# A change to a kernel

A Trainium2 kernel in Tile. Each change is traced through the code before it is run; then its result is given, and at the end why.

## The inputs

From the reference program:

~~~python
D_MODEL = 1024
BATCH = 1
SEQ = 256
DEPTH = 2
GRID_W = 64
CTX_LEN = 256
NORM_EPS = 1e-6
N_MOD = 6
D_RNN = 1024
LRU_HEADS = 16
LRU_BW = D_RNN // LRU_HEADS
LRU_C = 8.0
CONV_W = 4
CONV_LEFT = 2
RET_HEADS = 8
RET_DK = 64
RET_DV = 128
RET_CHUNK = 128
ATT_HEADS = 16
ATT_KV_HEADS = 4
ATT_HD = 64
ATT_WIN = 128
ATT_BLOCK = 128
ROPE_BASE = 10000.0
N_GROUPS = 4
EXPERTS_PER_GROUP = 8
N_EXPERTS = N_GROUPS * EXPERTS_PER_GROUP
TOP_K = 2
D_EXPERT = 512
MOE_BLOCK = 128
N_BRANCHES = 3
IN_SPLITS = (D_RNN, D_RNN, RET_HEADS * RET_DK, RET_HEADS * RET_DK, RET_HEADS * RET_DV,
             RET_HEADS * RET_DV, ATT_HEADS * ATT_HD, ATT_KV_HEADS * ATT_HD, ATT_KV_HEADS * ATT_HD,
             N_BRANCHES * D_MODEL)
D_IN = sum(IN_SPLITS)
CTX_STATE_PARTS = (0, 3, 4, 7, 8)
kernel_name = 'hybrid_lru_retention_swa_hmoe_dit'
~~~

The reference program's inputs, by name, type and shape:

~~~text
x: float32 [1, 256, 1024]
c: float32 [1, 1024]
ctx: float32 [1, 256, 1024]
c_ctx: float32 [1024]
w_mod: float32 [2, 1024, 6144]
b_mod: float32 [2, 6144]
norm1_g: float32 [2, 1024]
norm2_g: float32 [2, 1024]
w_in: float32 [2, 1024, 9728]
lru_conv_w: float32 [2, 4, 1024]
lru_conv_b: float32 [2, 1024]
lru_wa: float32 [2, 2, 16, 64, 64]
lru_ba: float32 [2, 2, 1024]
lru_wx: float32 [2, 2, 16, 64, 64]
lru_bx: float32 [2, 2, 1024]
lru_lambda: float32 [2, 2, 1024]
ret_lambda: float32 [2, 2, 8]
attn_sink: float32 [2, 16]
w_branch_a: float32 [2, 1024, 1024]
w_branch_b: float32 [2, 1024, 1024]
w_branch_c: float32 [2, 1024, 1024]
w_out: float32 [2, 1024, 1024]
router_group_w: float32 [2, 1024, 4]
router_group_b: float32 [2, 4]
router_expert_w: float32 [2, 1024, 32]
router_expert_b: float32 [2, 32]
expert_w_gate: float32 [2, 32, 1024, 512]
expert_w_up: float32 [2, 32, 1024, 512]
expert_w_down: float32 [2, 32, 512, 1024]
final_norm_g: float32 [1024]
~~~

## The kernel

This version passes the check below. Parts that the changes do not touch are left out, as marked.

~~~python
import collections
import math
from contextlib import ExitStack
import numpy as np
import concourse.bass as bass
import concourse.tile as tile
from concourse import mybir
from concourse._compat import with_exitstack
F32 = mybir.dt.float32
F32R = mybir.dt.float32r
I32 = mybir.dt.int32
AF = mybir.ActivationFunctionType
ALU = mybir.AluOpType
AX = mybir.AxisListType
P = 128
D = 1024
KT = D // P
SEG = 256
DEPTH = 2
EPS = 1e-6
D_IN = 9728
C_AX, C_AY, C_BQ, C_BK, C_BV, C_BG, C_CQ, C_CK, C_CV, C_GATE = (
    0, 1024, 2048, 2560, 3072, 4096, 5120, 6144, 6400, 6656)
NE = 32
DE = 512
CAP = 64
NEG = -1e30
RET_ORDER = [[[], [], [], [], ["k0", "q0", "v0", "g0", "v1", "g1", "k1", "q1", "v2", "g2", "v3", "g3"]],
             [["k0"], ["v0"], ["v1"], ["k1"], ["q0", "g0", "g1", "q1", "v2", "g2", "v3", "g3"]]]
RET_ORDER = [[[(s[0], int(s[1])) for s in part] for part in parts] for parts in RET_ORDER]
def _const_table():
    f32 = np.float32
    cols, at = [], {}
    def put(name, a):
        a = np.asarray(a, f32).reshape(P, -1)
        at[name] = (sum(c.shape[1] for c in cols), a.shape[1])
        cols.append(a)
    def inv(dim):
        return (f32(10000.0) ** (-(np.arange(0, dim, 2, dtype=f32) / f32(dim)))).astype(f32)
# ... lines 40 to 43 left out
    base = np.where((dd < 32)[:, None], row[None, :], col[None, :]).astype(f32)
    def rot(half):
        r = np.zeros((P, P), f32)
        for m in range(P):
            if m % (2 * half) < half:
                r[m + half, m] = -1.0
            else:
                r[m - half, m] = 1.0
        return r
# ... lines 53 to 70 left out
def body(ctx: ExitStack, tc: tile.TileContext, A, cst, at, out):
    nc = tc.nc
    sb = ctx.enter_context(tc.tile_pool(name="sb", bufs=1))
    psp = ctx.enter_context(tc.tile_pool(name="psp", bufs=8, space=bass.MemoryType.PSUM))
    BUFS = {"uT": 4, "yhl": 4, "y32": 2, "mg": 2, "raw": 2, "ws": 6, "dc": 1, "t4": 7, "t2": 11, "da": 1}
    SIZE = {"uT": 2048, "yhl": 2048, "y32": 2048, "mg": 2048, "raw": 2048, "ws": 1024, "dc": 2048, "t4": 1024,
            "t2": 512, "da": 640}
    cnt = [0]
    def T(tag, shape, dt=F32, name=None):
        cnt[0] += 1
        n = int(np.prod(shape[1:]))
        if tag in BUFS:
            assert n <= SIZE[tag], (tag, shape)
            return sb.tile(list(shape), dt, tag=tag, bufs=BUFS[tag], name=f"{name or tag}_{cnt[0]}",
                           padded_shape=[P, *shape[1:]] if shape[0] != P else None)
        return sb.tile(list(shape), dt, tag=tag, name=f"{name or tag}_{cnt[0]}")
    def S(shape, dt=F32, name="sm", bufs=2):
        cnt[0] += 1
        return sb.tile(list(shape), dt, tag=name, bufs=bufs, name=f"{name}_{cnt[0]}")
    def PS(shape, name="ps"):
        cnt[0] += 1
        return psp.tile(list(shape), F32, tag="ps", bufs=8, name=f"{name}_{cnt[0]}")
    act, dve, pool, pe = nc.scalar, nc.vector, nc.gpsimd, nc.tensor
    NCOL, NDR, NDA = cst.shape[1], at["cosa"][0], at["id"][0]
    cs = sb.tile([P, NCOL - NDA], F32, tag="cst", name="cst")
    nc.sync.dma_start(cs, cst[:, NDA:])
    dcs = {}
    def load_tables():
        dcs["r"] = T("dc", [P, NDR], name="dcr")
        nc.sync.dma_start(dcs["r"], cst[:, :NDR])
        dcs["a"] = T("da", [P, at["am"][0] - NDR], name="dca")
        nc.sync.dma_start(dcs["a"], cst[:, NDR:at["am"][0]])
    def load_mask():
        am = T("t2", [P, 2, P], name="am")
        nc.sync.dma_start(am, cst[:, at["am"][0]:NDA].rearrange("p (t n) -> p t n", t=2))
        dve.tensor_copy(amr, am)
    def C(name):
        o, n = at[name]
        if o >= NDA:
            return cs[:, o - NDA:o - NDA + n]
        return dcs["r"][:, o:o + n] if o < NDR else dcs["a"][:, o - NDR:o - NDR + n]
    amr = sb.tile([P, 2, P], F32R, tag="amr", name="amr")
    ident = C("id")
    identr = sb.tile([P, P], F32R, tag="identr", name="identr")
    dve.tensor_copy(identr, ident)
    ones = sb.tile([P, P], F32, tag="ones", name="ones")
    dve.memset(ones, 1.0)
    mhalf = sb.tile([P, 16], F32, tag="mhalf", name="mhalf")
    dve.memset(mhalf, -0.5)
    def rsqrt(dst, src, scale, n):
        pool.tensor_scalar(dst, src, scale, EPS, op0=ALU.mult, op1=ALU.add)
        pool.tensor_tensor(dst, dst, mhalf[:, :n].rearrange("p (a b) -> p a b", b=dst.shape[2])
                           if len(dst.shape) == 3 else mhalf[:, :n], op=ALU.pow)
    hd = tc.dram_tile([SEG, D], F32, name="h_dram")
    def src_rows(L, t):
        if L == 0:
            return A["ctx"][0, t * P:(t + 1) * P] if t < 2 else A["x"][0, (t - 2) * P:(t - 1) * P]
        return hd[(t - 2) * P:(t - 1) * P]
    class Dense:
        def __init__(self, seq):
            self.seq, self.at, self.raws, self.parts = seq, 0, {}, {}
        def load(self, upto):
            for i in range(len(self.raws), min(upto + 1, len(self.seq))):
                w2d, c0 = self.seq[i]
                self.raws[i] = T("raw", [P, 8, 256])
                nc.sync.dma_start(self.raws[i], w2d[:, c0:c0 + 256].rearrange("(k p) n -> p k n", p=P))
        def split(self, upto):
            for i in range(len(self.parts), min(upto + 1, len(self.seq))):
                self.load(i)
                raw, his, los = self.raws[i], [], []
                for kh in range(2):
                    hi = T("ws", [P, 4, 256], F32R, name="whi")
                    lo = T("ws", [P, 4, 256], F32R, name="wlo")
                    act.copy(hi, raw[:, 4 * kh:4 * kh + 4])
                    dve.tensor_sub(lo, raw[:, 4 * kh:4 * kh + 4], hi.bitcast(F32))
                    his.append(hi)
                    los.append(lo)
                self.parts[i] = his, los
        def ahead(self):
            self.load(self.at + 1)
            self.split(self.at)
        def step(self):
            i = self.at
            self.at += 1
            self.split(i)
            self.load(i + 2)
            self.split(i + 1)
            return self.parts[i]
        def T(self, x, n0, n1):
            xhi, xlo = x
            his, los = self.step()
            ps = [PS([P, n1 - n0], "pT") for _ in range(2)]
            for kh in range(2):
                for j in range(2):
                    for k in range(4):
                        kk = 4 * kh + k
                        wh, wl = his[kh][:, k, j * P:(j + 1) * P], los[kh][:, k, j * P:(j + 1) * P]
                        pe.matmul(ps[j], wh, xhi(kk)[:, n0:n1], start=kk == 0, stop=False)
                        pe.matmul(ps[j], wh, xlo(kk)[:, n0:n1], start=False, stop=False)
                        pe.matmul(ps[j], wl, xhi(kk)[:, n0:n1], start=False, stop=kk == 7)
                    tick()
            return ps
        def N(self, x, t0, t1):
            xhi, xlo = x
            his, los = self.step()
            res = []
            for b in range(t0 // 2, t1 // 2):
                ps = PS([P, 2, 256], "pN")
                for i in range(2):
                    t = 2 * b + i
                    for kk in range(8):
                        wh, wl = his[kk // 4][:, kk % 4], los[kk // 4][:, kk % 4]
                        xh, xl = xhi(kk)[:, t * P:(t + 1) * P], xlo(kk)[:, t * P:(t + 1) * P]
                        pe.matmul(ps[:, i], xh, wh, start=kk == 0, stop=False)
                        pe.matmul(ps[:, i], xh, wl, start=False, stop=False)
                        pe.matmul(ps[:, i], xl, wh, start=False, stop=kk == 7)
                    tick()
                res.append(ps)
            return res
    def dense_list(L):
# ... lines 191 to 196 left out
        def br(x, nm):
            return [s for dc in range(4) for s in ((w, C_GATE + D * x + 256 * dc), (A[nm][L], 256 * dc))]
        def cq(g):
            return [(w, C_CQ + 256 * g)]
# ... lines 201 to 205 left out
    sT = sb.tile([P, 8, 32], F32, tag="sT", name="sT")
# ... lines 207 to 215 left out
    for t in range(4):
        hs[t] = T("t4", [P, D], name="h0")
        nc.sync.dma_start(hs[t], src_rows(0, t))
    def load_mod(L, i, kq, tag):
        w = T(tag, [P, 2, D], name="wmod")
        nc.sync.dma_start(w, A["w_mod"][L, :, i * D:(i + 1) * D]
                          .rearrange("(p k) n -> p k n", k=8)[:, 2 * kq:2 * kq + 2])
        return w
    def load_bias(L, i):
        bt = T("t2", [P, SEG], name="bmod")
        pool.memset(bt, 0.0)
        for m in range(2):
            nc.sync.dma_start(bt[m::32, :], A["b_mod"][L, i * D:(i + 1) * D].rearrange("(g n) -> g n", g=4))
        return bt
    wmod, bmod = {}, {}
    rows, lam_all = [T("t2", [96, P], name="rows") for _ in range(DEPTH)], T("t2", [P, 64], name="lam")
    sinkb = sb.tile([P, 32], F32, tag="sinkb", name="sinkb")
    def load_small(n):
        if n == 2:
            for dst, nm in ((lam_all[:, 32:64], "ret_lambda"), (sinkb, "attn_sink")):
                nc.sync.dma_start(dst, bass.AP(tensor=A[nm].tensor, offset=A[nm].offset, ap=[[0, P], [1, 32]]))
            return
        L = 0 if n < 2 else 1
        for o, nr, nm in (((0, 8, "norm1_g"), (8, 32, "lru_conv_w"), (40, 8, "lru_conv_b")) if n == 0 else
                          ((48, 16, "lru_ba"), (64, 16, "lru_bx"), (80, 16, "lru_lambda")) if n == 1 else
                          ((0, 8, "norm1_g"), (8, 32, "lru_conv_w"), (40, 8, "lru_conv_b"), (48, 16, "lru_ba"),
                           (64, 16, "lru_bx"), (80, 16, "lru_lambda"))):
            src = A[nm][L] if len(A[nm].shape) == 2 else A[nm][L].rearrange("j d -> (j d)")
            nc.sync.dma_start(rows[L][o:o + nr, :], src.rearrange("(r c) -> r c", c=P))
    for n, tag in enumerate(["yhl"] * 4 + ["y32"] * 2 + ["mg"] * 2):
        wmod[1 - n // 4, n % 4] = load_mod(0, 1 - n // 4, n % 4, tag)
        if n in (0, 2):
# ... lines 248 to 250 left out
        if n == 5:
            dns[0].load(0)
    vec = []
    for L in range(DEPTH):
        ps = PS([P, 96])
        pe.transpose(ps, rows[L], ident[:96, :96])
        vt = sb.tile([P, 96], F32, tag=f"vec{L}", name=f"vec{L}")
# ... lines 258 to 261 left out
    sp = sb.tile([P, 64], F32, tag="sp", name="sp")
    if True:
        mx, ab, kf, r, e, w = (T("t2", [P, 64], name=f"spx{i}") for i in range(6))
        ki = T("t2", [P, 64], I32, name="spi")
        MAGIC = 12582912.0
# ... lines 267 to 288 left out
    spm = sb.tile([P, 2, 32], F32, tag="spm", name="spm")
    dve.tensor_scalar(spm[:, 0], sp[:, :32], -2.0, None, op0=ALU.mult)
    dve.tensor_scalar(spm[:, 1], sp[:, :32], -4.0, None, op0=ALU.mult)
    nsp = sb.tile([P, 32], F32, tag="nsp", name="nsp")
    dve.tensor_scalar(nsp, sp[:, 32:64], -1.0, None, op0=ALU.mult)
    mod_d = [[tc.dram_tile([2, D], F32, name=f"modd{L}_{i}") for i in range(6)] for L in range(DEPTH)]
    modT = [[None] * 6 for _ in range(DEPTH)]
    def mod_vec(L, i):
        ps = PS([P, SEG], "psmod")
        bt = bmod.pop(i, None) if L == 0 else None
        for kq in range(4):
            w = wmod.pop((i, kq), None) if L == 0 else None
            if w is None:
                w = load_mod(L, i, kq, "mg")
            for k in range(2):
                for g in range(4):
                    pe.matmul(ps[32 * g:32 * g + 32], sT[:, 2 * kq + k], w[:, k, g * SEG:(g + 1) * SEG],
                              start=(kq == 0 and k == 0), stop=(kq == 3 and k == 1), tile_position=(0, 32 * g))
            if kq == 2 and bt is None:
                bt = load_bias(L, i)
            yield
# ... lines 310 to 320 left out
        else:
            for m in range(2):
                nc.sync.dma_start(mod_d[L][i][m].rearrange("(g n) -> g n", g=4), mr[m::32, :])
        yield
    def bcast(dst, dram_row):
        nc.sync.dma_start(dst, bass.AP(tensor=dram_row.tensor, offset=dram_row.offset, ap=[[0, P], [1, D]]))
    soon, pend, fills, ticks, rate = collections.deque(), collections.deque(), [iter(())], [0], [1.0]
    def tick():
        ticks[0] += 1
        while soon:
            soon.popleft()()
        for _ in range(int(ticks[0] * rate[0]) - int((ticks[0] - 1) * rate[0])):
            if pend:
                pend.popleft()()
        if ticks[0] % 4:
            next(fills[0], None)
    def drain():
        while soon:
            soon.popleft()()
        while pend:
            pend.popleft()()
    def staged(units, step):
        rows = collections.defaultdict(list)
        for u, stages in enumerate(units):
            for off, order, fn in stages:
                rows[u * step + off].append((order, u, fn))
        return [[f for _, _, f in sorted(rows[n], key=lambda r: r[:2])] for n in range(min(rows), max(rows) + 1)]
    def push(rows):
        for fs in rows:
            pend.append(lambda fs=fs: [f() for f in fs])
    def split(dst_hi, dst_lo, src):
        act.copy(dst_hi, src)
        dve.tensor_sub(dst_lo, src, dst_hi.bitcast(F32))
# ... lines 354 to 356 left out
        def rest():
            pr = PS([P, SEG], "prot")
            pe.matmul(pr, C("rot" + kind), x[:, SEG:], start=True, stop=True)
            tmp = T("t2", [P, SEG], name="rtmp")
            dve.tensor_mul(tmp, pr, C("sin" + kind))
            dve.tensor_mul(x[:, SEG:], x[:, SEG:], C("cos" + kind))
            dve.tensor_add(x[:, SEG:], x[:, SEG:], tmp)
            if then:
                then(x)
        soon.append(rest)
        return x
    def rms_scale(x, junk):
        ss = S([P, 1], name="ss", bufs=4)
        act.activation(junk, x, AF.Square, accum_out=ss)
        rs = S([P, 1], name="rs", bufs=4)
        rsqrt(rs, ss, 1.0 / D, 1)
        return rs
    def norm1(L, hs):
        vt = vec[L]
        xs = {}
        xt = [T("uT", [P, 2, D], name="xn") for _ in range(2)]
        rs = {}
        for t in range(5):
# ... lines 380 to 388 left out
        for _ in range(2):
            hi.append(T("uT", [P, 4, 512], F32R, name="uhi"))
            lo.append(T("uT", [P, 4, 512], F32R, name="ulo"))
        us, early = {}, modT[L][0] is None
        pss = [PS([P, 4, P], "psu") for _ in range(8)]
# ... lines 394 to 416 left out
    def load_lru_w(L, c):
        wb = lru_w[L, c] = T("t4", [P, 2, 4, P], name="lruw")
        pool.memset(wb, 0.0)
        for di in range(2):
            for ty, nm in enumerate(("lru_wa", "lru_wx")):
                for par in range(2):
                    nc.sync.dma_start(
                        wb[64 * par:64 * par + 64, :, 2 * di + ty, 64 * par:64 * par + 64],
                        A[nm][L, di, 4 * c + par:4 * c + 4:2].rearrange("k i j -> i k j"))
    def lru(L, dn, u, q0, between):
        vt = vec[L]
        y = [T("y32", [P, 4, 512], name="ya") for _ in range(2)]
        for c in range(4):
            lru_block(L, dn, u, q0, vt, y, c)
            between(c)
        return y
    def lru_block(L, dn, x, q0, vt, y, c):
# ... lines 434 to 450 left out
        def gates(kk, di):
            if not st:
                tags = ("yhl", "mg", "mg") if L and c % 2 else ("yhl",) * 3
                st.update((n, T(tag, [P, 4, 512], name="l" + n)) for n, tag in zip("TQG", tags))
            Tt, Q, G = st["T"], st["Q"], st["G"]
# ... lines 456 to 468 left out
        py = dn.T(x, q0, 512)
# ... lines 470 to 480 left out
        def root():
            act.activation(st["T"], st["T"], AF.Sqrt, scale=-1.0)
# ... lines 483 to 506 left out
    def retention(L, dn, x, q0):
# ... lines 508 to 512 left out
        def table(h):
            of, ob = 16 * L + h, 16 * L + 8 + h
            lgf, spb = nsp[:, of:of + 1], sp[:, 32 + ob:33 + ob]
            tab = H[h]["tab"] = T("t4", [P, 2, 384], name="rtab")
            ta, tb = T("t2", [P, 256], name="rta"), T("t2", [P, 384], name="rtb")
            dve.scalar_tensor_tensor(ta, z[:, 256:512], lgf, mf, op0=ALU.mult, op1=ALU.add)
# ... lines 519 to 528 left out
        def score(h, jt):
            d, r = H[h], slice(64 * (h % 2), 64 * (h % 2) + 64)
            if jt == 0:
                d["sA"] = T("t2" if L else "t4", [P, 2, 512 - q0], name="rsA")
            ps = PS([P, 512], "prs")
            pe.matmul(ps[:, q0:], d["k"][r, jt * P:(jt + 1) * P], d["q"][r, q0:], start=True, stop=True)
            o = P - P * jt
            dve.tensor_mul(d["sA"][:, jt].rearrange("p (s n) -> p s n", n=SEG),
                           ps.rearrange("p (s n) -> p s n", s=2)[:, s0:], d["tab"][:, s0:, o:o + SEG])
        def score_lat(h):
            d, r = H[h], slice(64 * (h % 2), 64 * (h % 2) + 64)
            sB = d["sB"] = T("t2", [P, 2, SEG], name="rsB")
            ps = PS([P, 2, SEG], "prs2")
            for jt in range(2):
                pe.matmul(ps[:, jt], d["k"][r, SEG + jt * P:SEG + (jt + 1) * P], d["q"][r, SEG:], start=True, stop=True)
            for jt in range(2):
                o = P - P * jt
                dve.tensor_mul(sB[:, jt], ps[:, jt], d["tab"][:, 0, o:o + SEG])
        def value(h, ts):
            d, hh = H[h], h % 2
            if "py" not in d:
                d["py"] = PS([P, 4, P], "pry")
            for t in ts:
                ops = [(d["sA"][:, jt, (t - t0) * P:(t - t0 + 1) * P], jt) for jt in range(2)]
                if t >= 2:
                    ops += [(d["sB"][:, jt, (t - 2) * P:(t - 1) * P], 2 + jt) for jt in range(2)]
                for n, (sc, kt) in enumerate(ops):
                    pe.matmul(d["py"][:, t], sc, d["v"][:, kt, hh * P:(hh + 1) * P], start=n == 0, stop=n == len(ops) - 1)
# ... lines 557 to 570 left out
        def put(h):
            d, hh = H[h], h % 2
            if "y" not in st:
                st["y"] = [T("y32", [P, 4, 512], name="yb") for _ in range(2)]
            pt = PS([P, 4, P], "pryT")
            for t in range(t0, 4):
                pe.transpose(pt[:, t], d["sg"][:, t - t0, hh * P:(hh + 1) * P], ident)
            act.activation(st["y"][h // 4][:, h % 4, q0:], pt[:, t0:].rearrange("p t n -> p (t n)"), AF.Copy, scale=0.5)
# ... lines 579 to 583 left out
        K, Q, V = {}, {}, {}
        def keys(c):
            pk = dn.T(x, 0, 512)
            kt = T("t4", [P, 2, 512], name="rk2") if L else [T("t2", [P, 512], name="rk") for _ in range(2)]
            for i in range(2):
                K[2 * c + i] = rope_T(pk[i], 0.125, 0, "r", "rk", dst=kt[:, i] if L else kt[i])
        def queries(c):
            pq = dn.T(x, q0, 512)
            for i in range(2):
                Q[2 * c + i] = rope_T(pq[i], 1.0, q0, "r", "rq")
        def values(pr):
            V[pr] = T("t4", [P, 4, 256], name="rv")
            for b, ps in enumerate(dn.N(x, 0, 4)):
                act.copy(V[pr][:, 2 * b:2 * b + 2], ps)
        def gates(pr):
            sg = T("t2", [P, 2, 256], name="rg") if L else T("t4", [P, 4, 256], name="rg")
            for b, ps in enumerate(dn.N(x, t0, 4)):
                o = sg[:, 2 * b:2 * b + 2]
                act.activation(o, ps, AF.Tanh, scale=0.5)
                dve.scalar_tensor_tensor(o, o, 1.0, ps, op0=ALU.add, op1=ALU.mult)
            for hh in range(2):
                H[2 * pr + hh].update(k=K[pr], q=Q[pr], v=V[pr], sg=sg)
            n = 6 if pr else 7
            push(rows[:n] if pr < 3 else rows)
            del rows[:n]
        run = {"k": keys, "q": queries, "v": values, "g": gates}
        def early(c):
            for op, i in RET_ORDER[L][c]:
                run[op](i)
        def late(steps):
            for n, (op, i) in enumerate(RET_ORDER[L][4]):
                run[op](i)
                if n == (3 if L else 1):
                    push(steps)
            return st
        return early, late
    def attention(L, dn, x, q0):
# ... lines 621 to 623 left out
        def stack(kr, i):
            if i == 0:
                kk = T("dc", [P, 2, 2, 512], F32R, name="ak2")
                kk = [kk[:, 0], kk[:, 1]]
            else:
                kk = [T("t4", [P, 2, 512], F32R, name="ak2") for _ in range(2)]
            for g in range(2):
                r, o = slice(64 * g, 64 * g + 64), slice(64 - 64 * g, 128 - 64 * g)
# ... lines 632 to 636 left out
        for i in range(2):
            rope_T(pk[i], 1.0, 0, "a", "ak", lambda kr, i=i: stack(kr, i))
        v = T("t4", [P, 4, 256], name="av")
        for b, ps in enumerate(dn.N(x, 0, 4)):
            act.copy(v[:, 2 * b:2 * b + 2], ps)
# ... lines 642 to 664 left out
        def scale(d, ts):
            nt, pr, e = len(ts), d["p"], d["e"]
            dve.tensor_add(e[:, :nt], e[:, :nt], d["s"][:, :nt])
            dve.reciprocal(e[:, :nt], e[:, :nt])
            for i in range(nt):
                n = 512 // nt
                dve.tensor_scalar(pr[:, i * n:(i + 1) * n], pr[:, i * n:(i + 1) * n], e[:, i:i + 1], None, op0=ALU.mult)
        def flip(d, on_act):
            pt = PS([P, 4, P], "pat")
            for j in range(4):
                pe.transpose(pt[:, j], d["p"][:, j * P:(j + 1) * P], ident)
            d["pT"] = T("t2", [P, 4, P], name="apT")
            if on_act:
                act.copy(d["pT"], pt)
            else:
                dve.tensor_copy(d["pT"], pt)
        def value(G, pTs, g, hg):
            if hg == 0:
                G["py"] = PS([P, 4, P], "pay")
            nk = len(pTs[0])
            for kt in range(nk):
                for i in range(2):
                    pe.matmul(G["py"][64 * i:64 * i + 64, hg], v[:, kt, g * 64:g * 64 + 64], pTs[i][kt],
                              start=kt == 0, stop=kt == nk - 1, tile_position=(0, 64 * i))
        def put(G, g, s):
            if "y" not in ys:
                ys["y"] = [T("y32", [P, 4, 512], name="yc") for _ in range(2)]
            k = 2 * g
            for i in range(2):
# ... lines 694 to 702 left out
        def unit(d, g, hg, ts, more):
            units.append([(0, 0, lambda: score(d, g, hg, ts)), (1, 3, lambda: scale(d, ts)),
                          (2, 2, lambda n=len(units): flip(d, n % 2 == 0))] + more)
        for g in range(4):
            for s in range(q0 // SEG, 2):
                G = {}
                for hg in range(4):
                    ds = [{} for _ in range(1 if s == 0 else 2)]
                    def val(G=G, ds=ds, g=g, hg=hg, s=s):
                        value(G, [[ds[0]["pT"][:, 2 * i + kt] for kt in range(2)] for i in range(2)] if s == 0
                              else [[d["pT"][:, kt] for kt in range(4)] for d in ds], g, hg)
                    for i, d in enumerate(ds):
                        more = []
                        if i == len(ds) - 1:
                            more = [(3, 1, val)]
                            if hg == 3:
                                more.append((4, 4, lambda a=(G, g, s): put(*a)))
                        unit(d, g, hg, (0, 1) if s == 0 else (2 + i,), more)
        rows = staged(units, 1)
        per = 8 if q0 else 12
        def parts(qr, res):
            q = T("t4", [P, 2, 512], F32R, name="aq2")
            for hh in range(2):
                r, o = slice(64 * hh, 64 * hh + 64), slice(64 - 64 * hh, 128 - 64 * hh)
                act.copy(q[r, hh, q0:], qr[r, q0:])
                dve.tensor_sub(q[o, hh, q0:], qr[r, q0:], q[r, hh, q0:].bitcast(F32))
            res.append(q)
        def query(g):
            pq = dn.T(x, q0, 512)
            Q[g] = []
            for i in range(2):
                rope_T(pq[i], 0.125, q0, "a", "aq", lambda qr: parts(qr, Q[g]))
            push(rows[per * g:per * g + per] if g < 3 else rows[per * g:])
        return ys, query
    def split_y(y, q0, tag="yhl"):
        res = {}
        def part(k):
            if not res.get(k // 4):
                res[k // 4] = [T(tag[k // 4] if isinstance(tag, tuple) else tag, [P, 4, 512], F32R, name="y" + nm)
                               for nm in ("hi", "lo")]
            hi, lo = res[k // 4]
            yy = y() if callable(y) else y
            tc.keep_in_program_order(act.copy(hi[:, k % 4, q0:], yy[k // 4][:, k % 4, q0:]))
            dve.tensor_sub(lo[:, k % 4, q0:], yy[k // 4][:, k % 4, q0:], hi[:, k % 4, q0:].bitcast(F32))
        get = (lambda k: res[k // 4][0][:, k % 4]), (lambda k: res[k // 4][1][:, k % 4])
        return get, [[lambda k=k: part(k), lambda k=k: part(k + 1)] for k in range(0, 8, 2)]
    def gate(dn, u, q0):
        ths = []
        for p in dn.T(u, q0, 512):
            th = T("t2", [P, 512 - q0], name="gth")
            act.activation(th, p, AF.Tanh, scale=0.5)
            ths.append(th)
        return ths
    def product(x, dc, dn, y, ths, q0, mg):
        pb = dn.T(y, q0, 512)
        for j in range(2):
            d = 2 * dc + j
            dst = mg[d // 4][:, d % 4, q0:]
            if x == 0:
                dve.scalar_tensor_tensor(dst, ths[j], 1.0, pb[j], op0=ALU.add, op1=ALU.mult)
            else:
                dve.scalar_tensor_tensor(ths[j], ths[j], 1.0, pb[j], op0=ALU.add, op1=ALU.mult)
                dve.tensor_add(dst, dst, ths[j])
    def out_proj(L, dn, mm, q0, ex):
        t0 = q0 // P
        m2 = T("mg", [P, 2, D], name="mod2")
        for m in range(2 if L == 0 else 1):
            bcast(m2[:, m], mod_d[L][2][m])
        a2 = T("mg", [P, 2, D], name="a2")
        g2 = T("t4", [P, D], name="g2")
        bcast(g2, A["norm2_g"][L])
        for m in range(2 if L == 0 else 1):
            bcast(a2[:, m], mod_d[L][4][m])
            dve.scalar_tensor_tensor(a2[:, m], a2[:, m], 1.0, g2, op0=ALU.add, op1=ALU.mult)
        hs, vs = {}, {}
        for t in range(t0, 4):
            hs[t] = T("t4", [P, D], name="h")
            nc.sync.dma_start(hs[t], src_rows(L, t))
        if L == 0:
            v01 = T("uT", [P, 2, D], name="v01")
            vs = {t: v01[:, t] for t in range(2)}
        vs.update((t, T("t4", [P, D], name="v")) for t in (2, 3))
        for nch in range(4):
            ps = dn.N(mm, t0, 4)
            if nch == 1:
                ex.load(5)
            for b in range(t0 // 2, 2):
                for i in range(2):
                    t = 2 * b + i
                    tmp = T("t2", [P, 256], name="otmp")
                    cc = slice(256 * nch, 256 * nch + 256)
                    dve.scalar_tensor_tensor(tmp, ps[b - t0 // 2][:, i], 0.5, m2[:, 1 - b, cc], op0=ALU.mult, op1=ALU.mult)
                    dve.tensor_add(hs[t][:, cc], hs[t][:, cc], tmp)
                    dve.tensor_mul(vs[t][:, cc], hs[t][:, cc], a2[:, 1 - b, cc])
        return hs, vs
    def onehot(R, qd, NTL):
        OH = T("ws", [P, NTL, 4, CAP], F32R, name="OH")
        dve.tensor_tensor(OH, C("io")[:, None, None, :].to_broadcast([P, NTL, 4, CAP]),
                          R[:, :, 4 * qd:4 * qd + 4].unsqueeze(3).to_broadcast([P, NTL, 4, CAP]), op=ALU.is_equal)
        return OH
    def norm2_router(L, hs, vs, q0, ex):
        t0 = q0 // P
        NTL = 4 - t0
        s2 = T("raw", [P, 2, D], name="s2")
        for m in range(2 if L == 0 else 1):
            bcast(s2[:, m], mod_d[L][3][m])
        da = T("da", [P, 288 + 2 * NTL * NE], name="rt")
        wr = da[:, :288].rearrange("p (k n) -> p k n", k=8)
        W, R = (da[:, 288 + i * NTL * NE:288 + (i + 1) * NTL * NE].rearrange("p (t n) -> p t n", t=NTL) for i in range(2))
        nc.sync.dma_start(wr[:, :, 0:4], A["router_group_w"][L].rearrange("(k p) n -> p k n", p=P))
        nc.sync.dma_start(wr[:, :, 4:36], A["router_expert_w"][L].rearrange("(k p) n -> p k n", p=P))
        br = S([P, 36], name="br", bufs=1)
        for o, n, nm in ((0, 4, "router_group_b"), (4, 32, "router_expert_b")):
            s = A[nm][L]
            nc.sync.dma_start(br[:, o:o + n], bass.AP(tensor=s.tensor, offset=s.offset, ap=[[0, P], [1, n]]))
        ex.load(8)
        vh = [T("uT", [P, 2, D], F32R, name="vhi") for _ in range(NTL // 2)]
        vl = [T("uT", [P, 2, D], F32R, name="vlo") for _ in range(NTL // 2)]
        lg = T("t2", [P, NTL, 36], name="lg")
        junk = T("t4", [P, D], name="junk")
        for t in range(t0, 4):
            rs = rms_scale(hs[t], junk)
            dve.scalar_tensor_tensor(vs[t], vs[t], rs, s2[:, 1 if t < 2 else 0], op0=ALU.mult, op1=ALU.add)
        pl = PS([P, NTL, 36], "plg")
        for tl in range(NTL):
            vT = []
            for kh in range(2):
                ps = PS([P, 4, P], "pvT")
                for k in range(4):
                    kk = 4 * kh + k
                    pe.transpose(ps[:, k], vs[t0 + tl][:, kk * P:(kk + 1) * P], ident)
                vT.append(T("t2", [P, 4, P], name="vT"))
                (dve.tensor_copy if kh and L else act.copy)(vT[kh], ps)
            for k in range(8):
                pe.matmul(pl[:, tl], vT[k // 4][:, k % 4], wr[:, k], start=k == 0, stop=k == 7)
        dve.tensor_add(lg, pl, br[:, None, :].to_broadcast([P, NTL, 36]))
        for tl in range(NTL):
            split(vh[tl // 2][:, tl % 2], vl[tl // 2][:, tl % 2], vs[t0 + tl])
        def t3(n, name, tag=None):
            return T("t2", [P, NTL, n], name=name) if tag else S([P, NTL, n], name=name, bufs=1)
        def first_max(val, n, name):
            mx = t3(1, name + "m")
            dve.tensor_reduce(mx, val, axis=AX.X, op=ALU.max)
            eq = t3(n, name + "e")
            dve.tensor_tensor(eq, val, mx.to_broadcast([P, NTL, n]), op=ALU.is_equal)
            cand = t3(n, name + "c")
            io = C("io")[:, None, :n].to_broadcast([P, NTL, n])
            dve.scalar_tensor_tensor(cand, eq, -1000.0, io, op0=ALU.mult, op1=ALU.add)
            mn = t3(1, name + "n")
            dve.tensor_reduce(mn, cand, axis=AX.X, op=ALU.min)
            dve.tensor_tensor(eq, cand, mn.to_broadcast([P, NTL, n]), op=ALU.is_equal)
            return eq, mx
        ohg, gm = first_max(lg[:, :, 0:4], 4, "g")
        el = T("t2", [P, NTL, 4, 8], name="el")
        dve.tensor_mul(el, lg[:, :, 4:36].rearrange("p t (g e) -> p t g e", g=4),
                       ohg.unsqueeze(3).to_broadcast([P, NTL, 4, 8]))
        es = t3(8, "es8")
        dve.tensor_reduce(es, el.rearrange("p t g e -> p t e g"), axis=AX.X, op=ALU.add)
        oh1, m1 = first_max(es, 8, "e1")
        e2 = t3(8, "e2")
        dve.scalar_tensor_tensor(e2, oh1, NEG, es, op0=ALU.mult, op1=ALU.add)
        oh2, m2 = first_max(e2, 8, "e2x")
        M1 = T("t2", [P, NTL, 4, 8], name="M1")
        M2 = T("t2", [P, NTL, 4, 8], name="M2")
        for Mx, oh in ((M1, oh1), (M2, oh2)):
            dve.tensor_mul(Mx, ohg.unsqueeze(3).to_broadcast([P, NTL, 4, 8]),
                           oh.unsqueeze(2).to_broadcast([P, NTL, 4, 8]))
        M1, M2 = M1.rearrange("p t g e -> p t (g e)"), M2.rearrange("p t g e -> p t (g e)")
        M = T("t2", [P, NTL + 1, NE], name="M")
        dve.memset(M[:, NTL], 0.0)
        dve.tensor_add(M[:, :NTL], M1, M2)
        pr = PS([P, NTL + 1, NE], "prk")
        pe.matmul(pr, C("lt"), M, start=True, stop=False)
        for s in range(NTL):
            n = NTL - s
            pe.matmul(pr[:, s + 1:], ones, M[:, s:s + 1].to_broadcast([P, n, NE]), start=False, stop=s == NTL - 1)
        dve.scalar_tensor_tensor(R, pr[:, :NTL], 1.0, M[:, :NTL], op0=ALU.add, op1=ALU.mult)
        OH = onehot(R, 0, NTL)
        RT = T("t2", [NE, NTL, P], F32R, name="RT")
        pt = PS([NE, NTL, P], "pRT")
        for tl in range(NTL):
            pe.transpose(pt[:, tl], R[:, tl], ident)
        act.copy(RT, pt)
        ct = S([P, NE], name="ct", bufs=1)
        dve.tensor_copy(ct, pr[:, NTL])
        eg = t3(4, "eg")
        dve.tensor_sub(eg, lg[:, :, 0:4], gm.to_broadcast([P, NTL, 4]))
        act.activation(eg, eg, AF.Exp)
        gw = t3(1, "gw")
        dve.tensor_reduce(gw, eg, axis=AX.X, op=ALU.add)
        dve.reciprocal(gw, gw)
        dd = t3(1, "dd")
        dve.tensor_sub(dd, m2, m1)
        act.activation(dd, dd, AF.Exp)
        w1, w2 = t3(1, "w1"), t3(1, "w2")
        dve.tensor_scalar(w1, dd, 1.0, None, op0=ALU.add)
        dve.reciprocal(w1, w1)
        dve.tensor_mul(w1, w1, gw)
        dve.tensor_mul(w2, w1, dd)
        Wt = t3(NE, "Wt", 1)
        dve.tensor_mul(W, M1, w1.to_broadcast([P, NTL, NE]))
        dve.tensor_mul(Wt, M2, w2.to_broadcast([P, NTL, NE]))
        dve.tensor_add(W, W, Wt)
        nb = S([P, NE], name="nb", bufs=1)
        tm = S([P, NE], name="nbt", bufs=1)
        dve.tensor_scalar(nb, ct, float(CAP), None, op0=ALU.is_gt)
        for m in range(2, NTL * P // CAP):
            dve.tensor_scalar(tm, ct, float(CAP * m), None, op0=ALU.is_gt)
            dve.tensor_add(nb, nb, tm)
        en = S([P, NE], name="en", bufs=1)
        dve.tensor_tensor_scan(en, ones[:, :NE], nb, 0.0, op0=ALU.mult, op1=ALU.add)
        bs = S([P, NE], name="bs", bufs=1)
        dve.tensor_sub(bs, en, nb)
        dve.tensor_scalar(bs, bs, float(CAP), float(-CAP), op0=ALU.mult, op1=ALU.add)
        ov = t3(NE, "ov", 1)
        dve.tensor_scalar(ov, R, float(CAP), None, op0=ALU.is_gt)
        V = t3(NE, "V", 1)
        dve.tensor_add(V, R, bs[:, None, :].to_broadcast([P, NTL, NE]))
        dve.tensor_mul(V, V, ov)
        V12 = S([P, NTL, 2], name="V12", bufs=1)
        for i, Mx in enumerate((M1, M2)):
            dve.tensor_mul(Wt, V, Mx)
            dve.tensor_reduce(V12[:, :, i:i + 1], Wt, axis=AX.X, op=ALU.add)
        w12 = S([P, NTL, 2], name="w12", bufs=1)
        dve.tensor_copy(w12[:, :, 0:1], w1)
        dve.tensor_copy(w12[:, :, 1:2], w2)
        ni = S([1, 1], I32, name="ni", bufs=1)
        dve.tensor_copy(ni, en[0:1, NE - 1:NE])
        return dict(OH=OH, vh=vh, vl=vl, R=R, RT=RT, W=W, V12=V12, w12=w12, en=en, ni=ni, NTL=NTL, t0=t0)
    class Experts:
        def __init__(self, L, slots, extra):
            self.L, self.slots, self.extra, self.tiles = L, slots, extra, []
            self.seq = [(e0 + g, kind, kh) for e0 in range(0, NE, 2) for kind in ("gate", "up", "down")
                        for kh in range(2) for g in range(2)]
        def tag(self, i):
            n = len(self.slots)
            if i < n:
                return self.slots[i]
            return "mg" if i < n + self.extra else self.slots[(i - self.extra) % n]
        def load(self, n):
            for i in range(len(self.tiles), min(n, len(self.seq))):
                e, kind, kh = self.seq[i]
                src = A["expert_w_" + kind][self.L, e]
                rows = src.shape[0] // 2
                w = T(self.tag(i), [P, rows // P, src.shape[1]], name="we")
                nc.sync.dma_start(w, src[rows * kh:rows * kh + rows].rearrange("(k p) n -> p k n", p=P))
                self.tiles.append(w)
        def pair(self, p):
            self.load(12 * p + 12)
            t = self.tiles[12 * p:12 * p + 12]
            return {(kind, g): t[4 * i + g:4 * i + 4:2] for i, kind in enumerate(("gate", "up", "down"))
                    for g in range(2)}
    def swiglu(pg, pu, wsl, n):
        th = T("t2", [P, DE], name="mth")
        act.activation(th[:n], pg[:n], AF.Tanh, scale=0.5)
        dve.scalar_tensor_tensor(th[:n], th[:n], 1.0, pg[:n], op0=ALU.add, op1=ALU.mult)
        hh = T("t2", [P, DE], name="mh")
        dve.scalar_tensor_tensor(hh[:n], th[:n], wsl[:n], pu[:n], op0=ALU.mult, op1=ALU.mult)
        return hh
    def moe(L, r, ex, hs):
        NTL, t0 = r["NTL"], r["t0"]
        vh, vl, R, RT, W = r["vh"], r["vl"], r["R"], r["RT"], r["W"]
        acc = []
        ex.load(12)
        for qd in range(NE // 4):
            if qd == NE // 8:
                ex.load(12 * 2 * qd + len(ex.slots))
                moe_rest(L, r, acc)
            OH = r["OH"] if qd == 0 else onehot(R, qd, NTL)
            OHf = OH.rearrange("p t e s -> p t (e s)")
            xT = [T("ws", [P, 4, 256], name="xT") for _ in range(2)]
            for kp in range(4):
                ps = PS([P, 2, 256], "pxT")
                for i in range(2):
                    k = 2 * kp + i
                    n = 0
                    for tl in range(NTL):
                        for vv in (vh, vl):
                            pe.matmul(ps[:, i], vv[tl // 2][:, tl % 2, k * P:(k + 1) * P], OHf[:, tl],
                                      start=n == 0, stop=n == 2 * NTL - 1)
                            n += 1
                if kp % 2:
                    act.copy(xT[kp // 2][:, 2 * (kp % 2):2 * (kp % 2) + 2], ps)
                else:
                    dve.tensor_copy(xT[kp // 2][:, 2 * (kp % 2):2 * (kp % 2) + 2], ps)
            for pi in range(2):
                e0 = 4 * qd + 2 * pi
                pw = PS([P, 2], "pwsl")
                for tl in range(NTL):
                    pe.matmul(pw, OHf[:, tl, pi * P:(pi + 1) * P].bitcast(F32), W[:, tl, e0:e0 + 2],
                              start=tl == 0, stop=tl == NTL - 1)
                wsl = S([P, 1], name="wsl", bufs=2)
                for g in range(2):
                    dve.tensor_scalar(wsl[64 * g:64 * g + 64], pw[64 * g:64 * g + 64, g:g + 1], 0.5, None, op0=ALU.mult)
                prb = PS([P, NTL * P], "prb")
                sel = S([NE, 2, CAP], F32R, name="sel", bufs=2)
                dve.tensor_copy(sel, ident[:NE, e0:e0 + 2].unsqueeze(2).to_broadcast([NE, 2, CAP]))
                pe.matmul(prb, sel.rearrange("e g s -> e (g s)"), RT.rearrange("e t n -> e (t n)"),
                          start=True, stop=True)
                OHT = T("t2", [P, NTL * P], F32R, name="OHT")
                dve.tensor_scalar(OHT, prb, C("ip"), None, op0=ALU.is_equal)
                last = e0 == NE - 2
                if e0 == NE - 4:
                    m5 = [T("ws", [P, D], name="mod5") for _ in range(NTL // 2)]
                    for m in range(NTL // 2):
                        bcast(m5[m], mod_d[L][5][m])
                wts = ex.pair(e0 // 2)
                if last:
                    for tl in range(NTL):
                        a, h = acc[tl // 2][:, tl % 2], hs[t0 + tl]
                        dve.tensor_mul(a, a, m5[1 if t0 + tl < 2 else 0])
                        dve.tensor_add(h, h, a)
                pgu = {}
                for kind in ("gate", "up"):
                    ps = PS([P, DE], "p" + kind)
                    for k in range(8):
                        for g in range(2):
                            o = pi * P + 64 * g
                            pe.matmul(ps[64 * g:64 * g + 64], xT[k // 4][:, k % 4, o:o + 64],
                                      wts[kind, g][k // 4][:, k % 4], start=k == 0, stop=k == 7,
                                      tile_position=(0, 64 * g))
                    pgu[kind] = ps
                hh = swiglu(pgu["gate"], pgu["up"], wsl, P)
                pt = PS([P, 4, P], "phT")
                for f in range(4):
                    pe.transpose(pt[:, f], hh[:, f * P:(f + 1) * P], ident)
                hT = T("t2", [P, 4, P], name="hT")
                act.copy(hT, pt)
                yh, yl = T("t4", [P, D], F32R, name="myh"), T("t4", [P, D], F32R, name="myl")
                pd = [PS([P, 512], "pdn") for _ in range(2)]
                for f in range(4):
                    for half in range(2):
                        for g in range(2):
                            pe.matmul(pd[half][64 * g:64 * g + 64], hT[:, f, 64 * g:64 * g + 64],
                                      wts["down", g][f // 2][:, f % 2, 512 * half:512 * half + 512],
                                      start=f == 0, stop=f == 3, tile_position=(0, 64 * g))
                for half in range(2):
                    cc = slice(512 * half, 512 * half + 512)
                    act.copy(yh[:, cc], pd[half])
                    dve.tensor_sub(yl[:, cc], pd[half], yh[:, cc].bitcast(F32))
                if not acc:
                    acc += [T("mg", [P, 2, D], name="acc") for _ in range(NTL // 2)]
                for tl in range(NTL):
                    for half in range(2):
                        cc = slice(512 * half, 512 * half + 512)
                        ps = PS([P, 512], "pcb")
                        pe.matmul(ps, OHT[:, tl * P:(tl + 1) * P], yh[:, cc], start=True, stop=False)
                        pe.matmul(ps, OHT[:, tl * P:(tl + 1) * P], yl[:, cc], start=False, stop=True)
                        dst = acc[tl // 2][:, tl % 2, cc]
                        if last:
                            h = hs[t0 + tl][:, cc]
                            dve.tensor_mul(dst, ps, m5[1 if t0 + tl < 2 else 0][:, cc])
                            (pool if tl < NTL // 2 else dve).tensor_add(h, h, dst)
                        elif e0 == 0:
                            dve.tensor_copy(dst, ps)
                        else:
                            dve.tensor_add(dst, dst, ps)
    def moe_rest(L, r, acc):
        NTL, vh, vl, V12, w12 = r["NTL"], r["vh"], r["vl"], r["V12"], r["w12"]
        base = S([P, 1], name="base", bufs=1)
        dve.memset(base, 0.0)
        nblk = nc.values_load(r["ni"][0:1, 0:1], min_val=0, max_val=NTL * P * 2 // CAP)
        with tc.For_i(0, nblk, 1):
            ef = S([P, NE], name="ef", bufs=1)
            dve.tensor_scalar(ef, r["en"], float(CAP), base, op0=ALU.mult, op1=ALU.is_le)
            e1 = S([P, 1], name="e1f", bufs=1)
            dve.tensor_reduce(e1, ef, axis=AX.X, op=ALU.add)
            ei = S([1, 1], I32, name="ei", bufs=1)
            dve.tensor_scalar(ei, e1[0:1], float(NE - 1), None, op0=ALU.min)
            ev = nc.sync.value_load(ei[0:1, 0:1], min_val=0, max_val=NE - 1)
            vb = S([P, NTL, 2], name="vb", bufs=1)
            dve.tensor_scalar(vb, V12, base, None, op0=ALU.subtract)
            oh = [T("t2", [P, NTL, CAP], name="xoh") for _ in range(2)]
            for i in range(2):
                dve.tensor_tensor(oh[i], C("io")[:, None, :].to_broadcast([P, NTL, CAP]),
                                  vb[:, :, i:i + 1].to_broadcast([P, NTL, CAP]), op=ALU.is_equal)
            pw = PS([CAP, 2], "xpw")
            for i in range(2):
                for tl in range(NTL):
                    pe.matmul(pw[:, 0:1], oh[i][:, tl], w12[:, tl, i:i + 1], start=i + tl == 0,
                              stop=i == 1 and tl == NTL - 1)
            wsl = S([CAP, 1], name="xwsl", bufs=1)
            dve.tensor_scalar(wsl, pw[:, 0:1], 0.5, None, op0=ALU.mult)
# ... lines 1086 to 1091 left out
            OHT = T("t2", [CAP, NTL, P], F32R, name="xOHT")
# ... lines 1093 to 1104 left out
            for kind in ("gate", "up"):
                ps = PS([CAP, DE], "xp" + kind)
                for kq in range(4):
                    w = T("ws", [P, 2, DE], name="xw")
                    nc.sync.dma_start(w, A["expert_w_" + kind][L, bass.ds(ev, 1), 256 * kq:256 * kq + 256]
                                      .rearrange("a (k p) n -> p (a k) n", p=P))
                    for k in range(2):
                        pe.matmul(ps, xT[:, 2 * kq + k], w[:, k], start=kq + k == 0, stop=kq == 3 and k == 1)
                pgu[kind] = ps
            hh = swiglu(pgu["gate"], pgu["up"], wsl, CAP)
            pt = PS([P, 4, CAP], "xphT")
            for f in range(4):
                pe.transpose(pt[:, f], hh[:CAP, f * P:(f + 1) * P], ident[:CAP, :CAP])
            hT = T("t2", [P, 4, CAP], name="xhT")
            act.copy(hT, pt)
            wd = [T("ws", [P, D], name="xwd") for _ in range(4)]
            for f in range(4):
                nc.sync.dma_start(wd[f], A["expert_w_down"][L, bass.ds(ev, 1), P * f:P * f + P]
                                  .rearrange("a p n -> p (a n)"))
            yh, yl = T("t4", [CAP, D], F32R, name="xyh"), T("t4", [CAP, D], F32R, name="xyl")
            for half in range(2):
                cc = slice(512 * half, 512 * half + 512)
                ps = PS([CAP, 512], "xpd")
                for f in range(4):
                    pe.matmul(ps, hT[:, f], wd[f][:, cc], start=f == 0, stop=f == 3)
                act.copy(yh[:, cc], ps)
                dve.tensor_sub(yl[:, cc], ps, yh[:, cc].bitcast(F32))
            for tl in range(NTL):
                for half in range(2):
                    cc = slice(512 * half, 512 * half + 512)
                    ps = PS([P, 512], "xpc")
                    pe.matmul(ps, OHT[:, tl], yh[:, cc], start=True, stop=False)
                    pe.matmul(ps, OHT[:, tl], yl[:, cc], start=False, stop=True)
                    dst = acc[tl // 2][:, tl % 2, cc]
                    dve.tensor_add(dst, dst, ps)
            dve.tensor_scalar(base, base, float(CAP), None, op0=ALU.add)
    def mod_steps():
        for L, i in [(0, 2), (0, 4), (0, 3), (0, 5)] + [(1, i) for i in range(6)]:
            yield from mod_vec(L, i)
    fills[0] = mod_steps()
    for L in range(DEPTH):
        q0 = 0 if L == 0 else SEG
        dn = dns[L]
        if L == 0:
            load_lru_w(0, 0)
        u = norm1(L, hs)
        if L == 0:
            load_mask()
        load_tables()
        early, late = retention(L, dn, u, q0)
        ya = lru(L, dn, u, q0, early)
        ya, steps = split_y(ya, q0)
        push(steps[:3])
        yb = late(steps[3:])
        for _ in fills[0]:
            pass
        mg = [T("mg", [P, 4, 512], name="mg") for _ in range(2)]
        for dc in range(4):
            product(0, dc, dn, ya, gate(dn, u, q0), q0, mg)
        drain()
        yb, steps = split_y(yb["y"], q0)
        push(steps)
        yc, query = attention(L, dn, u, q0)
        rate[0] = 1.15 if L == 0 else 0.85
        query(0)
        query(1)
        for dc in range(4):
            product(1, dc, dn, yb, gate(dn, u, q0), q0, mg)
            if dc < 2:
                query(dc + 2)
        rate[0] = 1.0
        drain()
        yc, steps = split_y(yc["y"], q0)
        push(steps)
        mm, steps = split_y(mg, q0, ("y32", "uT"))
        for dc in range(4):
            ths = gate(dn, u, q0)
            drain()
            product(2, dc, dn, yc, ths, q0, mg)
            if dc:
                push(steps[:2] if dc == 1 else steps[dc:dc + 1])
        drain()
        ex = Experts(L, ["dc"] + ["yhl"] * 4 + ["y32"] * 2 + ["raw"] * 2 + (["uT"] * 2 + ["mg"] if L else []), 1 if L else 2)
        hs, vs = out_proj(L, dn, mm, q0, ex)
        r = norm2_router(L, hs, vs, q0, ex)
        moe(L, r, ex, hs)
        if L == 0:
            for t in (2, 3):
                nc.sync.dma_start(src_rows(1, t), hs[t])
            dns[1].ahead()
            load_lru_w(1, 0)
    fg = T("t4", [P, D], name="fg")
    bcast(fg, A["final_norm_g"])
    for t in (2, 3):
        rs = rms_scale(hs[t], T("t4", [P, D], name="junk"))
        dve.scalar_tensor_tensor(hs[t], hs[t], rs, fg, op0=ALU.mult, op1=ALU.mult)
        nc.sync.dma_start(out[0, (t - 2) * P:(t - 1) * P], hs[t])
_INS = ['x', 'c', 'ctx', 'c_ctx', 'w_mod', 'b_mod', 'norm1_g', 'norm2_g', 'w_in', 'lru_conv_w', 'lru_conv_b',
        'lru_wa', 'lru_ba', 'lru_wx', 'lru_bx', 'lru_lambda', 'ret_lambda', 'attn_sink', 'w_branch_a',
        'w_branch_b', 'w_branch_c', 'w_out', 'router_group_w', 'router_group_b', 'router_expert_w',
        'router_expert_b', 'expert_w_gate', 'expert_w_up', 'expert_w_down', 'final_norm_g']
def kernel(**inputs):
    import numpy as _np
    import concourse.bacc as _bacc
    import concourse.tile as _tile
    from concourse import mybir as _mybir
    from concourse.bass_utils import run_bass_kernel_spmd as _run
    nc = _bacc.Bacc("TRN2", target_bir_lowering=False, num_devices=1)
    arrays, aps = {}, {}
    for name in _INS:
        a = _np.ascontiguousarray(inputs[name])
        arrays[f"in_{name}_dram"] = a
        aps[name] = nc.dram_tensor(f"in_{name}_dram", a.shape, _mybir.dt.from_np(a.dtype), kind="ExternalInput").ap()
    table, at = _const_table()
    arrays["in_const_dram"] = table
    cst = nc.dram_tensor("in_const_dram", table.shape, _mybir.dt.from_np(table.dtype), kind="ExternalInput").ap()
    out = nc.dram_tensor("out_0_dram", (1, SEG, D), F32, kind="ExternalOutput").ap()
    with _tile.TileContext(nc) as tc:
        body(tc, aps, cst, at, out)
    r = _run(nc, [arrays], core_ids=[0])
    return r.results[0]["out_0_dram"]
~~~

## The check

Each version is built for the chip and then run in the instruction-level simulator with its race detector on. The run must end, and the outputs must be finite and agree with the reference within bounds. A version can fail by a data race, a semaphore race, a deadlock, NaN or inf, wrong values, a read of memory that it has not written, or a refusal by the build. The simulator fills memory that was never written with NaN and refuses most reads of bytes that still belong to an earlier tile. Tile gives a tile its slot at its first write; tiles of one tag take their slots in the order in which the code first writes them, while other ready work may be reordered; a deadlock over slots is found when the kernel is built.

## Change 1, to the kernel above

~~~diff
--- before.py
+++ after.py
@@ -784,8 +784,8 @@
         vs.update((t, T("t4", [P, D], name="v")) for t in (2, 3))
         for nch in range(4):
             ps = dn.N(mm, t0, 4)
-            if nch == 1:
-                ex.load(5)
+            if nch < 2:
+                ex.load((7 if nch else 3) if L else (5 if nch else 1))
             for b in range(t0 // 2, 2):
                 for i in range(2):
                     t = 2 * b + i
@@ -815,7 +815,7 @@
         for o, n, nm in ((0, 4, "router_group_b"), (4, 32, "router_expert_b")):
             s = A[nm][L]
             nc.sync.dma_start(br[:, o:o + n], bass.AP(tensor=s.tensor, offset=s.offset, ap=[[0, P], [1, n]]))
-        ex.load(8)
+        ex.load(10 if L else 8)
         vh = [T("uT", [P, 2, D], F32R, name="vhi") for _ in range(NTL // 2)]
         vl = [T("uT", [P, 2, D], F32R, name="vlo") for _ in range(NTL // 2)]
         lg = T("t2", [P, NTL, 36], name="lg")
@@ -963,6 +963,9 @@
         NTL, t0 = r["NTL"], r["t0"]
         vh, vl, R, RT, W = r["vh"], r["vl"], r["R"], r["RT"], r["W"]
         acc = []
+        m5 = [T("t4" if L else "ws", [P, D], name="mod5") for _ in range(NTL // 2)]
+        for m in range(NTL // 2):
+            bcast(m5[m], mod_d[L][5][m])
         ex.load(12)
         for qd in range(NE // 4):
             if qd == NE // 8:
@@ -1002,10 +1005,6 @@
                 OHT = T("t2", [P, NTL * P], F32R, name="OHT")
                 dve.tensor_scalar(OHT, prb, C("ip"), None, op0=ALU.is_equal)
                 last = e0 == NE - 2
-                if e0 == NE - 4:
-                    m5 = [T("ws", [P, D], name="mod5") for _ in range(NTL // 2)]
-                    for m in range(NTL // 2):
-                        bcast(m5[m], mod_d[L][5][m])
                 wts = ex.pair(e0 // 2)
                 if last:
                     for tl in range(NTL):
@@ -1184,17 +1183,19 @@
             if dc:
                 push(steps[:2] if dc == 1 else steps[dc:dc + 1])
         drain()
-        ex = Experts(L, ["dc"] + ["yhl"] * 4 + ["y32"] * 2 + ["raw"] * 2 + (["uT"] * 2 + ["mg"] if L else []), 1 if L else 2)
+        ex = Experts(L, (["uT"] * 2 if L else []) + ["dc"] + ["yhl"] * 4 + ["y32"] * 2 + ["raw"] * 2 + (["mg"] if L else []),
+                     1 if L else 2)
         hs, vs = out_proj(L, dn, mm, q0, ex)
         r = norm2_router(L, hs, vs, q0, ex)
+        if L == 1:
+            fg = T("t4", [P, D], name="fg")
+            bcast(fg, A["final_norm_g"])
         moe(L, r, ex, hs)
         if L == 0:
             for t in (2, 3):
                 nc.sync.dma_start(src_rows(1, t), hs[t])
             dns[1].ahead()
             load_lru_w(1, 0)
-    fg = T("t4", [P, D], name="fg")
-    bcast(fg, A["final_norm_g"])
     for t in (2, 3):
         rs = rms_scale(hs[t], T("t4", [P, D], name="junk"))
         dve.scalar_tensor_tensor(hs[t], hs[t], rs, fg, op0=ALU.mult, op1=ALU.mult)
~~~

### Trace

1. Hunks in order.
 - out_proj: `ex.load(5)` at nch 1 becomes load(3) then load(7) for L=1, and load(1) then load(5) for L=0. It touches tags uT, dc, yhl.
 - norm2_router: `ex.load(10 if L else 8)`. It touches y32 and raw.
 - moe head: `m5` is now allocated before `ex.load(12)`, with tag t4 (L=1, one tile) or ws (L=0, two tiles).
 - moe, e0 == 28: the old m5 allocation is removed.
 - Main loop: for L=1 the slot list starts with `["uT"] * 2`; the length is still 12 and extra is still 1.
 - `fg` (t4) moves from after the loop to before moe of L=1.

2. Slot map for L=1. `tag(i)` gives uT for 0,1; dc for 2; yhl for 3..6; y32 for 7,8; raw for 9,10; mg for 11. Tile 12 is mg through `i < n + self.extra`. Tile 13 gives slots[(13-1)%12] = slots[0] = uT, 14 is uT, 15 is dc, 23 is slots[10] = raw, 24 is slots[11] = mg. A middle tile, 96, gives slots[95%12 = 11] = mg. The last, 191, gives slots[190%12 = 10] = raw. Sizes: gate and up are [P,4,512] and down is [P,2,1024], 2048 elements each, and every tag named has SIZE 2048. mg keeps positions 11, 12 and 24 as before the change, so its order we11, acc, we12 is unaltered.

3. Does the early uT load at nch 0 find slots (uT has 4)? Before out_proj, u holds four (`uhi`, `ulo` twice). The last reader of u is `gate(dn, u, q0)` at dc = 3 of branch 2. `mm` comes from `split_y(mg, q0, ("y32", "uT"))` and takes two uT tiles in part(4); the last `drain()` comes before out_proj, so both are written earlier in the code than we0 and we1. Once u is released, mm holds two and we0, we1 take the other two. `v01` is taken only under `if L == 0`. There is no wait on anything later.

4. Do vh and vl then get slots? For NTL=2 there is one of each. uT order is mm-hi, mm-lo, we0, we1, vh, vl. vh and vl need the two mm tiles, whose last reads are the dn.N(mm) matmuls of nch = 3, traced before `split(vh...)`. we0 and we1 are released by pair 0, which itself reads xT built from vh and vl; vh does not wait for we0, so there is no cycle. Later we13 and we14 take over the slots of we0 and we1 while vh and vl stay live through the whole of moe: 2 + 2 = 4. This closes exactly at the pool size.

5. Sync queue order. At nch 0 the loads of we0..we2 are issued, and at nch 1 `dn.step()` may issue further raw loads behind them. Does an ex load wait for something that needs a later raw load? None of these depends on out_proj's weights. For L=0 the load(1) at nch 0 is dc under the same condition. we3..we6 (yhl) wait for yc's split tiles, read in `product(2, dc, ...)`, also earlier.

6. `ex.load(10)` for L=1 covers y32 (7, 8) and one raw (9). The old load(8) also ended with one raw, at index 7. y32 is held by mm's k<4 tiles until out_proj's last matmul. `s2` is in raw before it, so raw has s2 plus we9 = 2; the earlier dense raws were consumed by splits. we10 arrives in `ex.load(12)` and waits for s2, whose last read is the `vs[t]` scaling traced before. we11 takes an mg slot once m2 or a2 is dead, after out_proj.

7. m5 in ws for L=0 (6 slots, now two held for all of moe). Per qd the code needs OH 1 and xT 2, so 5 are in use; the next OH' takes the sixth. xT'0 waits for the old OH or xT, whose last readers (`pw` matmuls and gate/up matmuls) are earlier in PE order. Inputs of those readers come from earlier work, so the wait ends.

8. moe_rest at qd = 4 uses ws for `xw` (one at a time) and `wd = [... for _ in range(4)]`, all four live together, since each half's loop reads wd[0..3]. 2 + 4 = 6: exactly full. OH and xT of qd 3 have no readers left, and the OH of qd 4 is built after `moe_rest(L, r, acc)`. The xw tiles are dead once the up matmuls finish, before wd is read. Lines 1086-1091 and 1093-1104 are left out; the printed `xT[:, 2 * kq + k]` is last read by the up matmuls, so even if its tag were ws, wd[3] would only wait for that. No printed line keeps a fifth ws tile live beside wd.

9. Sizes and data of m5: [P, D] is 1024, equal to SIZE of ws and t4. Who writes mod_d[L][5]? `for _ in fills[0]: pass` in L=0 exhausts mod_steps, which yields (0,5) and (1,0..5); both rows are traced before either moe. For L=1 the reader index is `1 if t0 + tl < 2 else 0`; with t0 = 2 it is 0, and one tile exists. For L=0, m = 0, 1 gives two tiles and two rows. The removed block had no wait of its own; Tile makes the edge from DMA to `dve.tensor_mul(a, a, m5...)`.

10. t4 for L=1 (7 slots): g2, hs2, hs3, v2, v3, junk, then fg as the seventh. m5 is the eighth and needs g2, last read by the a2 product in out_proj: free. yh and yl of the first pair need two of v2, v3, junk; v2 and v3 are last read in `split(vh...)`, junk is last written in rms_scale. Held through moe: hs2, hs3, fg, m5 = 4, leaving 3 for yh/yl. In L=0, hs[0..3] are four held tiles with the same 3 left, and the same moe and moe_rest code runs on them, so the count in L=1 is no tighter than one the passing version already meets. After moe the two `junk` tiles need at most two more with hs2, hs3, fg held: 5.

11. Is `fg` defined and unchanged at its use? It is bound in the last layer's iteration, L=1, and the final loop reads it as an operand with `hs[t]`. It is written once by DMA and never overwritten. The DMA reads an ExternalInput. No new compute operand changes engine or memory.

12. After moe of L=0, `dns[1].ahead()` splits into four ws tiles, first written after m5, OH and xT. m5's last read is the final pair's `dve.tensor_mul(dst, ps, m5[...])`; the slots then free. The prefetch `ex.load(12 * 2 * qd + len(ex.slots))` is 108 for L=1 and 105 for L=0, same as before; for L=1, tiles 96..107 follow pair 7's tiles slot for slot.

13. Weighing. PSUM use is unchanged, no operand is illegal, no tag grows, and every moved read has its writer earlier. The riskiest new access is the four wd tiles in ws beside the two held m5 tiles, which fit 6 exactly and are closed by `wd = [T("ws", [P, D], name="xwd") for _ in range(4)]` being preceded by the last xT and xw reads. Second is we0/we1 ahead of vh/vl in uT, closed by mm's release after out_proj. The left-out moe_rest lines leave a small doubt. The forecast is a pass.

Verdict before the run: it passes the check (chance of passing: 89 in 100).

### Result

The version deadlocked.

~~~text
DeadlockException: Deadlock detected!
Tile base_3424_18120 (needed by I-18121, InstMemset from kernel.py::1062) is waiting for a slot of tag 'base' of pool 'sb' (bufs=1); all of that tag's slots are held by base_1695_9301.
Tile dca_2077_11102 (needed by I-11103, InstDMACopy from kernel.py::102) is waiting for a slot of tag 'da' of pool 'sb' (bufs=1); all of that tag's slots are held by rt_1309_7619.
Tile sel_1817_9964 (needed by I-9965, InstTensorCopy from kernel.py::1002) is waiting for a slot of tag 'sel' of pool 'sb' (bufs=2); all of that tag's slots are held by sel_1749_9626, sel_1775_9748.
Tile xw_1710_9439 (needed by I-9317, BassTileLoopBlock from kernel.py::1064) is waiting for a slot of tag 'ws' of pool 'sb' (bufs=6); only 2 of that tag's slots are held (by mod5_1383_7871, mod5_1384_7872), but this control-flow block can't start until as many are free as its body uses.
Tile we_1751_9631 (needed by I-9632, InstDMACopy from kernel.py::948) is waiting for a slot of tag 'yhl' of pool 'sb' (bufs=4); all of that tag's slots are held by we_1686_9283, we_1692_9295, we_1693_9297, we_1694_9299.
Tile we_1752_9633 (needed by I-9634, InstDMACopy from kernel.py::948) is waiting for a slot of tag 'y32' of pool 'sb' (bufs=2); all of that tag's slots are held by we_1687_9285, we_1688_9287.
Tile we_1777_9753 (needed by I-9754, InstDMACopy from kernel.py::948) is waiting for a slot of tag 'raw' of pool 'sb' (bufs=2); all of that tag's slots are held by we_1689_9289, we_1690_9291.
Tile we_1779_9757 (needed by I-9758, InstDMACopy from kernel.py::948) is waiting for a slot of tag 'dc' of pool 'sb' (bufs=1); all of that tag's slots are held by we_1691_9293.
If the tiles on a line above must be live at the same time, raise bufs= for their tag or give some of them another tag.
  line 1223, in kernel: with _tile.TileContext(nc) as tc:
~~~

## Trying a fix

The `xw_1710_9439` line names the root: the `BassTileLoopBlock` from line 1064, `moe_rest`'s `For_i`, needs its body's `ws` slots free together before it starts. Only `mod5_1383_7871` and `mod5_1384_7872` hold `ws`, leaving 4 of 6, which is too few. The printed body has `xw` and four `wd`; a left-out `xT` is likely in the tag too. Step 8 counted live tiles, not the block's entry demand. The two L=0 `m5` tiles are released only after pair 15, behind the loop: a cycle. The `base`, `dca`, `sel` and `we` lines are work queued behind it. The early `m5` allocation set it off. A repair must keep L=0's `m5` out of `ws` until the loop is over; L=1's one tile in `t4` can stay early.

~~~diff
--- before.py
+++ after.py
@@ -964,7 +964,11 @@
         vh, vl, R, RT, W = r["vh"], r["vl"], r["R"], r["RT"], r["W"]
         acc = []
-        m5 = [T("t4" if L else "ws", [P, D], name="mod5") for _ in range(NTL // 2)]
-        for m in range(NTL // 2):
-            bcast(m5[m], mod_d[L][5][m])
+        m5 = []
+        def load_m5():
+            for m in range(NTL // 2):
+                m5.append(T("t4" if L else "ws", [P, D], name="mod5"))
+                bcast(m5[m], mod_d[L][5][m])
+        if L:
+            load_m5()
         ex.load(12)
         for qd in range(NE // 4):
@@ -1006,4 +1010,6 @@
                 dve.tensor_scalar(OHT, prb, C("ip"), None, op0=ALU.is_equal)
                 last = e0 == NE - 2
+                if not L and e0 == NE - 4:
+                    load_m5()
                 wts = ex.pair(e0 // 2)
                 if last:
~~~

At L=0 no `mod5` holds `ws` when the loop starts, and the two tiles come at e0 == 28 as in the passing version. At L=1 `ws` holds none. The remaining risk is `t4` at L=1: hs2, hs3, `fg` and `m5` leave 3 of 7, the same as four hs tiles leave at L=0. The new `uT` order at L=1, hidden by the first fault, totals 4 of 4 with `vh` and `vl`. Both counts favour a pass. Chance of passing: 88 in 100.

The patched version passed the check.

The run confirms that the deadlock is gone with `m5` late at L=0, with L=1's early `t4` load kept. It cures the fault and gives up L=0's early `m5` load. "A repair must keep" is too strong: the message also offers a larger `bufs=`, untried here. The `xT` in `ws` was a guess at left-out lines. No other printed place needs mending.

## Why change 1 failed

The rule comes from the message: a control-flow block cannot start until as many slots are free as its body uses. The message does not print that number; it is above 4, and at most 6, since the first kernel passes with six. There `m5` was first written at e0 == 28, after the loop, so at the loop no `ws` slot was held by a tile that only later pairs release.

On a chip. The build stops while the instructions are being ordered, so no program exists and nothing reaches a chip.

The trace in hindsight. Step 8 went wrong. It reached the right place, `moe_rest` at qd = 4 beside the two held `m5` tiles, but counted the peak of printed tiles live together: "2 + 4 = 6: exactly full". It assumed, without checking, that the loop takes and returns slots one by one, as straight-line code does, and that `wd` could reuse what `xw` had freed.

The printed body writes twelve `ws` tiles, eight `xw` and four `wd`, against four slots left; the left-out lines may write more. A peak of 6 in 6 left nothing spare, so how the loop claims its slots was the question to settle.

Step 13 repeated the error by calling this access closed. Step 7's straight-line count of `OH`, `xT` and `m5` is not contradicted by the runs, and step 10's `t4` count for L=1 agrees with the pass of the patched version, which keeps `m5` and `fg` early there.

To carry over. When a change makes a tile live across a Tile loop whose body writes the same tag, compare the slots left free with the smaller of the tag's `bufs` and the number of tiles of that tag that the body writes, since by this message the block waits for the slots its body uses before it starts. That smaller number is an upper bound on what the body can use. With as many slots free the block can start as far as this tag goes; with fewer free the case is open until the version is built, since the message does not print the block's own count. A peak counted from the tiles live together is not a safe measure in its place.
